# A change to a kernel

A Trainium2 kernel in Tile for eight cores. Each change is traced through the code before it is run; then its result is given, and at the end why.

## The inputs

From the reference program:

~~~python
D_MODEL = 1024
BATCH = 1
SEQ = 512
DEPTH = 1
PLE_DIM = 256
D_FF = 2816
GM_HEADS = 4
GM_HEAD_DIM = 128
GM_WIDTH = GM_HEADS * GM_HEAD_DIM
GM_CHUNK = 128
DN_HEADS = 4
DN_HEAD_DIM = 128
DN_WIDTH = DN_HEADS * DN_HEAD_DIM
DN_CHUNK = 64
N_DIR = 2
CONV_WIDTH = 5
MIX_WIDTH = GM_WIDTH + DN_WIDTH
EPS = 1e-6
SPLITS = (GM_WIDTH, 2 * GM_WIDTH, 2 * GM_WIDTH + 3 * DN_WIDTH, 2 * GM_WIDTH + 4 * DN_WIDTH,
          2 * GM_WIDTH + 4 * DN_WIDTH + N_DIR * DN_HEADS)
IN_COLS = 2 * GM_WIDTH + 4 * DN_WIDTH + 2 * N_DIR * DN_HEADS
kernel_name = 'hybrid_gmlp_gdn_macaron_encoder'
_drawn_inputs = setup_float32
def setup_float32(seed: int = 0) -> dict:
    key = jax.random.key(0)
    ks = jax.random.split(key, 32)
    f32 = jnp.float32
    L = DEPTH
    def nrm(i, shape, scale):
        return jax.random.normal(ks[i], shape, f32) * scale
    def gain(i, shape):
        return 1.0 + nrm(i, shape, 0.05)
    x = nrm(0, (BATCH, SEQ, D_MODEL), 1.0)
    p = nrm(1, (DEPTH, BATCH, SEQ, PLE_DIM), 1.0)
    a_log = jnp.log(jax.random.uniform(ks[13], (L, N_DIR, DN_HEADS), f32, 1.0, 16.0))
    dt = jnp.exp(jax.random.uniform(ks[14], (L, N_DIR, DN_HEADS), f32, math.log(1e-3), math.log(1e-1)))
    dt_bias = dt + jnp.log(-jnp.expm1(-dt))
    return {
        'x': x,
        'p': p,
        'ffn1_norm': gain(2, (L, D_MODEL)),
        'ffn1_w_gate': nrm(3, (L, D_MODEL, D_FF), D_MODEL ** -0.5),
        'ffn1_w_up': nrm(4, (L, D_MODEL, D_FF), D_MODEL ** -0.5),
        'ffn1_w_down': nrm(5, (L, D_FF, D_MODEL), D_FF ** -0.5),
        'mix_norm': gain(6, (L, D_MODEL)),
        'w_in': nrm(7, (L, D_MODEL, IN_COLS), D_MODEL ** -0.5),
        'gm_ln_g': gain(8, (L, GM_HEADS, GM_HEAD_DIM)),
        'gm_ln_b': nrm(9, (L, GM_HEADS, GM_HEAD_DIM), 0.02),
        'gm_ws': nrm(10, (L, GM_HEADS, GM_CHUNK, GM_CHUNK), GM_CHUNK ** -0.5),
        'gm_bs': 1.0 + nrm(11, (L, GM_HEADS, GM_CHUNK), 0.1),
        'dn_conv_w': nrm(12, (L, CONV_WIDTH, 3 * DN_WIDTH), CONV_WIDTH ** -0.5),
        'dn_a_log': a_log,
        'dn_dt_bias': dt_bias,
        'dn_out_norm': gain(15, (L, DN_HEAD_DIM)),
        'w_out': nrm(16, (L, MIX_WIDTH, D_MODEL), MIX_WIDTH ** -0.5),
        'ffn2_norm': gain(17, (L, D_MODEL)),
        'ffn2_w_gate': nrm(18, (L, D_MODEL, D_FF), D_MODEL ** -0.5),
        'ffn2_w_up': nrm(19, (L, D_MODEL, D_FF), D_MODEL ** -0.5),
        'ffn2_w_down': nrm(20, (L, D_FF, D_MODEL), D_FF ** -0.5),
        'ple_proj': nrm(21, (L, PLE_DIM, D_MODEL), PLE_DIM ** -0.5),
        'ple_norm': gain(22, (L, D_MODEL)),
        'ple_gate_norm': gain(23, (L, D_MODEL)),
        'ple_gate_w': nrm(24, (L, D_MODEL, D_MODEL), D_MODEL ** -0.5),
        'ple_gate_b': nrm(25, (L, D_MODEL), 0.02),
        'final_norm': gain(26, (D_MODEL,)),
    }
def setup_float32(seed=0):
    import zlib
    import numpy as np
    out = dict(_drawn_inputs(seed))
    spreads = {}
    factors = {'gm_ln_g': 3.47,
     'gm_ln_b': 8.0,
     'dn_out_norm': 3.674,
     'ffn2_norm': 3.811,
     'ple_norm': 10.168,
     'ple_gate_norm': 25.493,
     'ple_gate_b': 60.864}
    for name, (base, spread) in spreads.items():
        noise = np.random.default_rng([zlib.crc32(name.encode()), seed]).standard_normal(out[name].shape)
        drawn = base * np.exp(spread * noise) if base else spread * noise
        out[name] = __import__('jax').numpy.asarray(drawn.astype(out[name].dtype))
    for name, factor in factors.items():
        out[name] = (out[name] * factor).astype(out[name].dtype)
    return out
def setup_inputs():
    return {k: jnp.asarray(v).astype(jnp.bfloat16) for k, v in setup_float32(0).items()}
~~~

## The kernel

This version passes the check below. Parts that the changes do not touch are left out, as marked.

~~~python
import ml_dtypes
import numpy as np
import concourse.bass as bass
from concourse import mybir
AF = mybir.ActivationFunctionType
OP = mybir.AluOpType
BF = mybir.dt.bfloat16
F32 = mybir.dt.float32
I32 = mybir.dt.int32
GROUPS = [list(range(8))]
EPS = 1e-6
RB_MAGIC = 1597463007.0
def input_shard_spec():
    head = ("core_a", "core_b")
    every = ("core_a", "core_b", "hbm")
    return {
        "x": (None, every, None),
        "p": (None, None, every, None),
        "ffn1_w_gate": (None, None, every),
        "ffn1_w_up": (None, None, every),
        "ffn1_w_down": (None, every, None),
        "ffn2_w_gate": (None, None, every),
# ... lines 23 to 34 left out
        before = (i[:, None] <= i[None, :]) if d == 0 else (i[:, None] >= i[None, :])
# ... lines 36 to 48 left out
        def compact(m):
            return np.concatenate([m[0:64, 0:64], m[64:128, 64:128]], axis=0)
# ... lines 51 to 53 left out
        bts.append(np.concatenate(slots, axis=1))
# ... lines 55 to 62 left out
def kernel(tc, ins, outs):
# ... lines 64 to 68 left out
    NB = tb_np.shape[2]
# ... lines 70 to 72 left out
    tabc = nc.inline_tensor(cf_np, name="tabc")
    def after(dep, on):
        tc.add_manual_dep(
            dep.ins, on.ins.name,
            mybir.DependencyInfo(mybir.DependencyClass.Sync, mybir.DependencyReason.DATA),
            reason="order",
        )
    with tc.sbuf_pool(name="sb", bufs=1) as pool, tc.psum_pool(name="ps", bufs=8) as pp:
        cur = [pool]
        def T(name, shape, dt=BF, tag=None, bufs=None, pl=None):
            kw = {}
            if tag:
                kw = dict(tag=tag, bufs=bufs or 1)
            return (pl or cur[-1]).tile(shape, dt, name=name, **kw)
        def open_pool(name):
            cm = tc.tile_pool(name=name, bufs=1, reuse_waits="tile")
            cur.append(cm.__enter__())
            return cm
        def close_pool(cm):
            cur.pop()
            cm.__exit__(None, None, None)
        def PS(name, dt=F32):
            return pp.tile([128, 512 if dt == F32 else 1024], dt, name=name, tag="bank")
        V, S, G, PE, SY = nc.vector, nc.scalar, nc.gpsimd, nc.tensor, nc.sync
        every0 = [T(f"every0_{i}", [128, 8, 4, 64]) for i in range(2)]
        every1 = [T(f"every1_{i}", [128, 8, 4, 64]) for i in range(2)]
        every2 = every0
        gall = T("gall", [128, 8, 1, 16])
        PIECES = ((0, 4), (4, 2), (6, 2))
        rs1 = [T(f"rs1_{i}", [128, 8, n, 64]) for i, (_, n) in enumerate(PIECES)]
        rs2 = rs1
        yrecv = T("yrecv", [128, 8, 2, 64])
        shared = [*[t[:] for t in every0], *[t[:] for t in every1], gall[:], yrecv[:], *[t[:] for t in rs1]]
        with tc.collective(replica_groups=GROUPS, shared_outs=shared, sems=16) as cc, \
                tc.manual_schedule(engines={mybir.EngineType.Activation, mybir.EngineType.PE, mybir.EngineType.DVE, mybir.EngineType.Pool}):
            sem = iter(cc.sems)
            def gather(out, inp):
                s = next(sem)
                inc = cc.remote_dma_broadcast_einops(out, inp, remote_sem=s, repeat="R p a b -> S p R a b")
                cc.wait_inc(s, inc, acquire=[out])
            def alltoall(out, inp):
                s = next(sem)
                inc = cc.remote_dma_broadcast_einops(out, inp, remote_sem=s, rearrange="R p S a b -> S p R a b")
                cc.wait_inc(s, inc, acquire=[out])
# ... lines 117 to 128 left out
            def load_ffn(g_, u_, d_, which):
                r = []
                if g_ is not None:
                    r.append(SY.dma_start(out=g_[:], in_=ins[f"ffn{which}_w_gate"][0].rearrange("(k p) c -> p k c", p=128)))
                r.append(SY.dma_start(out=u_[:], in_=ins[f"ffn{which}_w_up"][0].rearrange("(k p) c -> p k c", p=128)))
                wd = ins[f"ffn{which}_w_down"][0]
                r.append(SY.dma_start(out=d_[:, 0:2, :], in_=wd[0:256, :].rearrange("(k p) c -> p k c", p=128)))
                r.append(SY.dma_start(out=d_[0:96, 2, :], in_=wd[256:352, :]))
                return r
# ... lines 138 to 147 left out
            LNEXP, EXPTANH, SILU, GELU = "natural_log_exp_and_others", "exp_and_others", "silu_and_others", "gelu_apprx_tanh_and_others"
            table = S.preload_act_table_set
            def newton(v, n, name, iters=2):
# ... lines 151 to 167 left out
                return y
            def rsqrt_act(src, n, scale, name):
                l = T(name + "_l", [128, n], F32)
                S.activation(l[:], src, AF.Ln, bias=epst[:], scale=scale)
                y = T(name + "_y", [128, n], F32)
                S.activation(y[:], l[:], AF.Exp, scale=-0.5)
                return y[:]
            def norm_T(parts, gcol, tag, out, before=None, wait=None, dest=None):
                sq = T("sq" + tag, [128, 8, 64])
                hg = T("hg" + tag, [128, 8, 64], F32)
                pn = PS("pn" + tag)
                def sums(d0, n):
                    for k in range(d0, d0 + n):
                        PE.matmul(pn[:, 0:64], ones[:], sq[:, k, :], start=k == 0, stop=k == 7)
                for i, (hp, d0, n) in enumerate(parts):
                    if before:
                        before(i)
                    if i == 1:
                        sums(*parts[0][1:])
                        if before:
                            before(2)
                    S.activation(sq[:, d0:d0 + n, :].rearrange("p k t -> p (k t)"), hp, AF.Square)
                    V.tensor_tensor(hg[:, d0:d0 + n, :], hp.rearrange("p (k t) -> p k t", k=n),
                                    gcol[:, d0:d0 + n].unsqueeze(2).to_broadcast([128, n, 64]), OP.mult)
                sums(*parts[1][1:])
                if wait:
                    wait()
                y = rsqrt_act(pn[:, 0:64], 64, 1.0 / 1024, "nn" + tag)
                G.tensor_tensor(out[:, 6:8, :], hg[:, 6:8, :], y.unsqueeze(1).to_broadcast([128, 2, 64]), OP.mult)
                r = V.tensor_tensor(out[:, 0:4, :], hg[:, 0:4, :], y.unsqueeze(1).to_broadcast([128, 4, 64]), OP.mult)
                if dest:
                    gather(dest[0][:], out[:, 0:4, :])
                V.tensor_tensor(out[:, 4:6, :], hg[:, 4:6, :], y.unsqueeze(1).to_broadcast([128, 2, 64]), OP.mult)
                if dest:
                    gather(dest[1][:], out[:, 4:8, :])
                return r
            def warm(rhs, n, tag):
                pwm = PS("warm" + tag)
                for i in range(n):
                    PE.matmul(pwm[:, 0:rhs.shape[-1]], ones[:], rhs, start=True, stop=True)
            def hilo(parts, tag):
                hi, lo = T("hi" + tag, [128, 512]), T("lo" + tag, [128, 512])
                for hp, d0, n in parts:
                    cs = slice(d0 * 64, (d0 + n) * 64)
                    S.activation(hi[:, cs], hp, AF.Copy)
                    V.tensor_tensor(lo[:, cs], hp, hi[:, cs], OP.subtract)
                return hi, lo
# ... lines 215 to 217 left out
            for dk in range(8):
                PE.matmul(px[dk // 4][:, dk % 4 * 64:(dk % 4 + 1) * 64], xown[:, dk * 128:(dk + 1) * 128], ident[0:64, 0:64], start=True, stop=True)
            pc0 = PS("pc0", BF)
            PE.transpose(pc0[:, 0:8], c0_r[:], ident[0:8, 0:8])
            col0 = T("col0", [128, 8], F32)
            V.tensor_copy(col0[:], pc0[:, 0:8])
            n0 = T("n0", [128, 8, 64])
            n0op = norm_T([(px[0][:, 0:256], 0, 4), (px[1][:, 0:256], 4, 4)], col0[:], "x", n0, dest=every0)
            table(SILU)
            for dm in load_ffn(None, w1u, w1d, 1):
                after(dm, n0op)
            cols_r = T("cols_r", [40, 128])
            SY.dma_start(out=cols_r[0:8, :], in_=ins["mix_norm"][0].rearrange("(k p) -> k p", p=128))
            SY.dma_start(out=cols_r[8:16, :], in_=ins["ffn2_norm"][0].rearrange("(k p) -> k p", p=128))
            SY.dma_start(out=cols_r[16:24, :], in_=ins["ple_gate_norm"][0].rearrange("(k p) -> k p", p=128))
            SY.dma_start(out=cols_r[24:25, :], in_=ins["dn_out_norm"][0:1, :])
# ... lines 234 to 250 left out
            cf = T("cf", [128, 256], F32)
            ws_r = T("ws_r", [128, 128])
            bs_r = T("bs_r", [1, 128])
            lng, lnb_ = T("lng", [128, 128]), T("lnb", [128, 128])
            pown = T("pown", [64, 256])
            identf = cf[:, 0:128]
            fcol, bcol = tf[:, 0:1], tf[:, 1:2]
            warm(n0[:].rearrange("p k t -> p (k t)"), 7, "0")
            colv = T("colv", [128, 40], F32)
            mixg, ffn2g, pleg, outn = colv[:, 0:8], colv[:, 8:16], colv[:, 16:24], colv[:, 24:25]
            diag = T("diag", [128, 15, 128])
            scf = T("scf", [128, 16], F32)
            ea = T("ea", [128, 8], F32)
            zp = [T(f"zp{j}", [128, 516]) for j in range(3)]
# ... lines 265 to 285 left out
            FFW = ((0, 128), (128, 128), (256, 96))
            def merge_tail(wg, wu, eng, tag, pl):
                wm = T("wm" + tag, [128, 8, 192], pl=pl)
                for o, w_, a, n in ((0, wg, 256, 64), (128, wg, 320, 32), (64, wu, 256, 64), (160, wu, 320, 32)):
                    eng.tensor_copy(wm[:, :, o:o + n], w_[:, :, a:a + n])
                return wm
            def ffn(mov, wg, wu, wd, wm, dests, tag, mid=None):
                hT = T("hT" + tag, [128, 3, 512])
                SG = lambda i: T(f"sg{tag}{i}", [128, 512], F32, tag="sg", bufs=3, pl=pool)
                pgs = [PS(f"pg{tag}{f}") for f in range(2)]
                for kh in range(2):
                    for f in range(2):
                        for k in range(4 * kh, 4 * kh + 4):
                            PE.matmul(pgs[f][:], wg[:, k, f * 128:(f + 1) * 128], mov(k, 0, 8), start=k == 0, stop=k == 7)
                sgs = [SG(0), SG(1)]
                for f in range(2):
                    S.activation(sgs[f][:], pgs[f][:], AF.Silu)
                pA, pB, sA = PS("pA" + tag), PS("pB" + tag), SG(2)
                if mid:
                    mid()
                for k in range(8):
                    PE.matmul(pA[:], wm[:, k, 0:128], mov(k, 0, 8), start=k == 0, stop=k == 7)
                S.activation(sA[64:128, :], pA[0:64, :], AF.Silu)
                V.tensor_tensor(hT[0:64, 2, :], sA[64:128, :], pA[64:128, :], OP.mult)
                for k in range(8):
                    for hf in range(2):
                        PE.matmul(pB[hf * 64:(hf + 1) * 64, 0:256], wm[:, k, 128:192], mov(k, 4 * hf, 4 * hf + 4), start=k == 0, stop=k == 7)
                for hf in range(2):
                    S.activation(sA[hf * 64 + 32:hf * 64 + 64, 0:256], pB[hf * 64:hf * 64 + 32, 0:256], AF.Silu)
                    V.tensor_tensor(hT[64:96, 2, hf * 256:(hf + 1) * 256], sA[hf * 64 + 32:hf * 64 + 64, 0:256], pB[hf * 64 + 32:hf * 64 + 64, 0:256], OP.mult)
                table(LNEXP)
                for f in range(2):
                    pu = PS(f"pu{tag}{f}")
                    for k in range(8):
                        PE.matmul(pu[:], wu[:, k, f * 128:(f + 1) * 128], mov(k, 0, 8), start=k == 0, stop=k == 7)
                    V.tensor_tensor(hT[:, f, :], sgs[f][:], pu[:], OP.mult)
                snds = [T(f"snd{tag}{piece}", [128, 8, n, 64], tag=f"snd{piece}", pl=pool) for piece, (_, n) in enumerate(PIECES)]
                pds = {}
                def down(dk, fs):
                    if dk not in pds:
                        pds[dk] = PS(f"pd{tag}{dk}")
                    for f in fs:
                        m = FFW[f][1]
                        PE.matmul(pds[dk][:], wd[0:m, f, dk * 128:(dk + 1) * 128], hT[0:m, f, :], start=f == 0, stop=f == 1)
                for dk in range(3):
                    down(dk, (0, 2))
                for piece, (d0, n) in enumerate(PIECES):
                    for q in range(n):
                        dk = d0 + q
                        down(dk, (1,) if dk < 3 else (0, 2, 1))
                        src = pds[dk][:].rearrange("p (s t) -> p s t", s=8)
                        if q % 2:
                            ev = S.activation(snds[piece][:, :, q, :], src, AF.Copy)
                        else:
                            V.tensor_copy(snds[piece][:, :, q, :], src)
                    alltoall(dests[piece][:], snds[piece][:])
                return ev
            def reduce_piece(recv, prs, piece):
                d0, n = PIECES[piece]
                pr, o = prs[d0 // 4], (d0 % 4) * 64
                for r in range(8):
                    PE.matmul(pr[:, o:o + n * 64], halfid[:], recv[piece][:, r, :, :].rearrange("p a b -> p (a b)"),
                              start=False, stop=r == 7, skip_group_check=True)
            def reduce_norm(recv, prs, gcol, tag, out, wrhs, nw2, dest):
                parts = [(prs[0][:, 0:256], 0, 4), (prs[1][:, 0:256], 4, 4)]
                norm_T(parts, gcol, tag, out, lambda i: reduce_piece(recv, prs, i),
                       (lambda: warm(wrhs, nw2, "s" + tag)) if nw2 else None, dest)
                return parts
            cur.pop()
            wm1 = merge_tail(w1g, w1u, V, "1", p1pool)
            lastev = ffn(lambda k, a, b: every0[k // 4][:, a:b, k % 4, :], w1g, w1u, w1d, wm1, rs1, "a", setup1)
            close_pool(p1)
            plate = open_pool("plate")
            w2g, w2u, w2d = T("w2g", [128, 8, 352]), T("w2u", [128, 8, 352]), T("w2d", [128, 3, 1024])
            wout, plew, gw = T("wout", [128, 8, 1024]), T("plew", [128, 2, 1024]), T("gw", [128, 8, 1024])
            plen, fin = T("plen", [128, 512]), T("fin", [128, 512])
            gb_r = T("gb_r", [1, 1024])
            cur.append(pool)
            mids = []
            for j, off in ((3, 512), (4, 0)):
                mids.append(SY.dma_start(out=wz[:, j, :, :], in_=wi[:, :, bass.ds(head * 128 + off, 128)]))
            mids.append(SY.dma_start(out=cf[:], in_=tabc[:, :]))
            mids.append(SY.dma_start(out=ws_r[:], in_=ins["gm_ws"][0, 0]))
            mids.append(SY.dma_start(out=bs_r[:], in_=ins["gm_bs"][0]))
            mids.append(SY.dma_start(out=lng[:], in_=ins["gm_ln_g"][0].partition_broadcast(128).rearrange("p o d -> p (o d)")))
            mids.append(SY.dma_start(out=lnb_[:], in_=ins["gm_ln_b"][0].partition_broadcast(128).rearrange("p o d -> p (o d)")))
            mids.append(SY.dma_start(out=pown[:], in_=ins["p"][0, 0]))
            for dm in mids:
                after(dm, lastev)
            pr1 = [PS("pr1a"), PS("pr1b")]
            for dk in range(8):
                PE.matmul(pr1[dk // 4][:, dk % 4 * 64:(dk % 4 + 1) * 64], xown[:, dk * 128:(dk + 1) * 128], ident[0:64, 0:64],
                          start=dk % 4 == 0, stop=False, skip_group_check=True)
            S.activation(ea[:], scf[:, 0:8], AF.Exp)
            n1 = T("n1", [128, 8, 64])
            h1p = reduce_norm(rs1, pr1, mixg, "m", n1, None, 0, every1)
            pw = PS("pw", BF)
            PE.transpose(pw[:, 0:128], ws_r[:], ident)
            pab = PS("pab")
            for hf in range(2):
                for k in range(8):
                    PE.matmul(pab[hf * 64:(hf + 1) * 64, 0:16], n1[:, k, :], wab16[:, k, :], start=k == 0, stop=k == 7)
            ab = T("ab", [128, 16], F32)
            V.tensor_tensor(ab[:, 0:8], pab[:, 0:8], scf[:, 8:16], OP.add)
# ... lines 390 to 401 left out
            ghl = T("ghl", [128, 1, 16])
            V.tensor_copy(ghl[:, 0, :], gv16[:])
            V.tensor_tensor(ghl[64:128, 0, :], gv16[64:128, :], ghl[64:128, 0, :], OP.subtract)
            gather(gall[:], ghl[:])
            table(EXPTANH)
            h1hi, h1lo = hilo(h1p, "1")
            V.tensor_copy(wsT[:], pw[:, 0:128])
            warm(n1[:].rearrange("p k t -> p (k t)"), 3, "1")
            og = T("og", [128, 256], F32)
            pm = open_pool("pm")
            pz = {}
            def zproj(j, ks):
                if j not in pz:
                    pz[j] = [PS(f"pz{j}a"), PS(f"pz{j}b")]
                for k in ks:
                    for hf in range(2):
                        PE.matmul(pz[j][hf][:, 0:256], wz[:, j, k, :], every1[k // 4][:, 4 * hf:4 * hf + 4, k % 4, :], start=k == 0, stop=k == 7)
            def zevac(j):
                r = V.tensor_copy(zp[j][:, 2:258], pz[j][0][:, 0:256])
                S.activation(zp[j][:, 258:514], pz[j][1][:, 0:256], AF.Copy)
                return r
            rows, pcv = [None] * 3, [None] * 3
            def conv(j, cs):
                if pcv[j] is None:
                    pcv[j] = PS(f"pcv{j}")
# ... lines 427 to 431 left out
            def silu2(j):
                rows[j] = T(f"rows{j}", [128, 4, 128])
                tw = T("tw", [128, 512], F32, tag="tw", bufs=2)
                S.activation(tw[:], pcv[j][:], AF.Tanh, scale=0.5)
                V.scalar_tensor_tensor(rows[j][:].rearrange("p c d -> p (c d)"), tw[:], 1.0, pcv[j][:], OP.add, OP.mult)
            def l2(r, nm):
                ss = l2_acts(r, nm)
                return l2_rest(r, nm, ss)
            def l2_acts(r, nm):
                jk = T("l2j" + nm, [128, 128], F32)
                ss = T("l2r" + nm, [128, 4], F32)
                for c in (2, 3):
                    S.activation(jk[:], r[:, c, :], AF.Square, accum_out=ss[:, c:c + 1])
                return ss
            def l2_rest(r, nm, ss):
# ... lines 447 to 452 left out
                return v[:]
            def b4(col4):
                return col4.unsqueeze(2).to_broadcast([128, 4, 128])
            def scale4(out, in_, col4):
                for c in range(4):
                    V.tensor_scalar(out[:, c, :], in_[:, c, :], col4[:, c:c + 1], None, OP.mult)
# ... lines 459 to 501 left out
            def dexp(dst, pe):
                for c in range(4):
                    S.activation(dst[:, c, :], pe[:, c * 128:(c + 1) * 128], AF.Exp, bias=ngc[:, c:c + 1])
# ... lines 505 to 540 left out
            def lev(l):
                return tb[:, 896 + l * 64:896 + (l + 1) * 64].unsqueeze(1).to_broadcast([128, 4, 64])
            D1, D2, D0 = T("D1", [128, 4, 64]), T("D2", [128, 4, 64]), T("D0", [128, 4, 64])
            V.scalar_tensor_tensor(D2[:], DTc[:], -1.0, lev(1), OP.mult, OP.mult)
            V.scalar_tensor_tensor(D1[:], DTc[:], -1.0, lev(0), OP.mult, OP.mult)
            zevac(2)
            V.scalar_tensor_tensor(D0[:], pdb[:, 512:768].rearrange("p (c m) -> p c m", c=4), -1.0, lev(6), OP.mult, OP.mult)
            dexp(DT, pe1)
            zg = T("zg", [128, 256], F32)
            S.activation(zg[:], pzg[:, 0:256], AF.Tanh, scale=0.5)
            V.scalar_tensor_tensor(og[:], zg[:], 1.0, pzg[:, 0:256], OP.add, OP.mult)
            G.tensor_scalar(og[:], og[:], hout[:], None, OP.mult)
            table(GELU)
            pv = PS("pv")
            def f_pv(c):
                for k in range(8):
                    PE.matmul(pv[:, c * 128:(c + 1) * 128], n2h[:, k, 2 * c:2 * c + 2, :].rearrange("p s t -> p (s t)"), wz[:, 3, k, :], start=k == 0, stop=k == 7)
            f_pv(0)
# ... lines 559 to 579 left out
            QKT = T("QKT", [128, 4, 128])
# ... lines 581 to 585 left out
            def bank(nm):
                if nm not in banks:
                    banks[nm] = PS(nm)
                return banks[nm]
            tws = {}
            def f_tw(j):
                rows[j] = T(f"rows{j}", [128, 4, 128])
                tws[j] = T("tw", [128, 512], F32, tag="tw", bufs=2)
                S.activation(tws[j][:], pcv[j][:], AF.Tanh, scale=0.5)
            def f_rows(j):
                V.scalar_tensor_tensor(rows[j][:].rearrange("p c d -> p (c d)"), tws[j][:], 1.0, pcv[j][:], OP.add, OP.mult)
            def f_rv():
                G.tensor_tensor(R[:, :, 0:128], rows[2][:], b4(hbeta[:]), OP.mult)
            def f_gl():
                V.tensor_scalar(hbeta[:], beta, 0.5, None, OP.mult)
                V.tensor_scalar(gl12[:, 2:3], gl[:, 2:3], bcol, None, OP.mult)
                V.tensor_scalar(gl12[:, 3:4], gl[:, 1:2], bcol, None, OP.mult)
                V.scalar_tensor_tensor(gl12[:, 0:1], gl[:, 1:2], fcol, gl12[:, 2:3], OP.mult, OP.add)
                V.scalar_tensor_tensor(gl12[:, 1:2], gl[:, 2:3], fcol, gl12[:, 3:4], OP.mult, OP.add)
            hbeta, gl12 = T("hbeta", [128, 4], F32), T("gl12", [128, 4], F32)
            def f_gv():
                S.activation(gv[:], pv[:, 0:256], AF.Gelu_apprx_tanh)
            def f_pkk():
                for c in range(4):
                    cs = slice(c * 128, (c + 1) * 128)
                    PE.matmul(bank("pkk")[:, cs], knT[:, cs], knT[:, cs], start=True, stop=True)
            def f_d7():
                for c in range(4):
                    PE.transpose(pdb[:, c * 128:(c + 1) * 128], DT7[:, c, :], ident)
                S.activation(D7[:].rearrange("p c m -> p (c m)"), pdb[:, 0:512], AF.Copy)
            def f_n7():
                V.scalar_tensor_tensor(N7[:], bank("pkk")[:].rearrange("p (c m) -> p c m", c=4), -1.0, D7[:], OP.mult, OP.mult)
            def f_stats():
                for c in range(2):
                    bst = T(f"bst{c}", [128, 6], F32)
                    V.bn_stats(bst[:], gv[:, c * 128:(c + 1) * 128])
                    V.bn_aggr(mv[:, c, :], bst[:])
                V.tensor_scalar(lr[:], mv[:, :, 1], EPS, None, OP.add)
                G.tensor_tensor(lr[:], lr[:], nhalf[:, 0:2], OP.pow)
            def f_ln():
                for c in range(2):
                    V.tensor_scalar(vt[:, c, :], gv[:, c * 128:(c + 1) * 128], mv[:, c, 0:1], lr[:, c:c + 1], OP.subtract, OP.mult)
                G.tensor_tensor(vt[:], vt[:], lng[:].unsqueeze(1).to_broadcast([128, 2, 128]), OP.mult)
                G.tensor_tensor(vln[:], vt[:], lnb_[:].unsqueeze(1).to_broadcast([128, 2, 128]), OP.add)
            def f_puu(ks):
                for k in ks:
                    PE.matmul(bank("puu")[:, 0:256], wz[:, 4, k, :], n2h[:, k, :, :], start=k == 0, stop=k == 7)
            def f_kd():
                V.tensor_scalar(kdf[:], kd[:], fcol, None, OP.mult)
                V.tensor_scalar(kdb[:], kd[:], bcol, None, OP.mult)
            qs = {}
            def f_qa():
                jk = T("l2jq", [128, 128], F32)
                ss = qs["ss"] = T("l2rq", [128, 4], F32)
                for c in range(4):
                    S.activation(jk[:], rows[1][:, c, :], AF.Square, accum_out=ss[:, c:c + 1])
            def f_qb():
                ss, v = qs["ss"], T("l2vq", [128, 4], F32)
                V.tensor_scalar(ss[:], ss[:], 4 * EPS, None, OP.add)
                G.tensor_tensor(v[:], ss[:], nhalf[:], OP.pow)
                qs["rq"] = v[:]
            def f_qn():
                V.tensor_scalar(rqs[:], qs["rq"], 128.0 ** -0.5, None, OP.mult)
                scale4(dQ, idq, rqs[:])
                V.tensor_tensor(rqe[:], rqs[:], eG, OP.mult)
            def zevac_s(j):
                for hf in range(2):
                    S.activation(zp[j][:, 2 + 256 * hf:258 + 256 * hf], pz[j][hf][:, 0:256], AF.Copy)
            def f_pq():
                for c in range(4):
                    PE.matmul(bank("pq")[:, c * 128:(c + 1) * 128], rows[1][:, c, :], dQ[:, c, :], start=True, stop=True)
                S.activation(qnT[:], bank("pq")[:], AF.Copy)
            def f_pqk():
                for c in range(4):
                    cs = slice(c * 128, (c + 1) * 128)
                    PE.matmul(bank("pqk")[:, cs], knT[:, cs], qnT[:, cs], start=True, stop=True)
                V.tensor_tensor(QKT[:], bank("pqk")[:].rearrange("p (c m) -> p c m", c=4), DT[:], OP.mult)
            def z1(*ks):
                return lambda: zproj(1, ks)
            def call(f, *a):
                return lambda: f(*a)
            fa = {2: (z1(0, 1), f_kd, f_gl),
                  3: (z1(4, 5), call(f_rows, 2), f_rv),
                  4: (call(conv, 1, (0, 1)), f_n7),
                  5: (call(f_puu, range(4)), call(f_rows, 1)),
                  6: (f_stats,)}
            fb = {2: (z1(2, 3), f_gv, call(f_tw, 2)),
                  3: (z1(6, 7), call(zevac_s, 1), f_pkk, f_d7),
                  4: (call(conv, 1, (2, 3)), call(f_tw, 1)),
                  5: (call(f_puu, range(4, 8)), f_qa),
                  6: (f_qb,)}
            CH = ((0, 3), (1, 2))
            hvs = [slice(hf * 64, (hf + 1) * 64) for hf in range(2)]
            XY = [XY1[:, :, 0:4:3, :], XY1[:, :, 1:3, :]]
            for l in range(2, 7):
                P = [None, None]
                p2s = [None, None]
# ... lines 683 to 692 left out
                for s_ in range(2):
# ... lines 694 to 701 left out
                    if l < 6:
                        V.tensor_tensor(XYn[:], p24, XY[s_], OP.add)
                    else:
                        V.tensor_tensor(XYn[:, 1], p24[:, 1], XY[s_][:, 1], OP.add)
                    XY[s_] = XYn[:]
                for fn in fb[l]:
                    fn()
            f_qn()
            tRs, ZTs = [None, None], [None, None]
            for s_ in range(2):
                pt = PS(f"pt{s_}")
                pZ = PS(f"pZ{s_}")
                PE.matmul(pZ[:, 0:256], ident, idq[:, 0:2, :].rearrange("p c m -> p (c m)"), start=True, stop=False, skip_group_check=True)
                for i, c in enumerate(CH[s_]):
                    for hs in hvs:
# ... lines 717 to 722 left out
                if s_ == 0:
                    V.tensor_copy(ZT[:].rearrange("p c m -> p (c m)"), pZ[:, 0:256])
                    S.activation(tR[:].rearrange("p c d -> p (c d)"), pt[:], AF.Copy)
                else:
                    S.activation(ZT[:].rearrange("p c m -> p (c m)"), pZ[:, 0:256], AF.Copy)
                    V.tensor_copy(tR[:].rearrange("p c d -> p (c d)"), pt[:])
            f_ln()
            un = [T(f"un{s_}", [128, 2, 2, 128]) for s_ in range(2)]
            for s_ in range(2):
                pu = PS(f"sol{s_}")
                for i in range(2):
                    PE.matmul(pu[:, i * 256:(i + 1) * 256], ZTs[s_][:, i, :], tRs[s_][:, i, :], start=True, stop=True)
                if s_ == 0:
                    S.activation(un[s_][:].rearrange("p c j d -> p (c j d)"), pu[:], AF.Copy)
                else:
                    V.tensor_copy(un[s_][:].rearrange("p c j d -> p (c j d)"), pu[:])
            f_pq()
            for c in range(4):
                S.activation(dE[:, c, :], idq[:, c, :], AF.Copy, scale=rqe[:, c:c + 1])
            where = {0: (0, 0), 3: (0, 1), 1: (1, 0), 2: (1, 1)}
            def uc(c):
                return un[where[c][0]][:, where[c][1], 0, :]
            def nwc(c):
                return un[where[c][0]][:, where[c][1], 1, :]
            pst = PS("pst")
            PE.matmul(pst[:, 0:128], kdf[:, 0, :], uc(0), start=True, stop=False)
# ... lines 749 to 752 left out
            AT = T("AT", [128, 2, 128])
# ... lines 754 to 761 left out
            def step(nm, i, s_in, cf_, cb_):
                ps_ = PS(nm)
                o = ps_[:, 0:128]
                PE.matmul(o, kdf[:, cf_, :], uc(cf_), start=True, stop=False)
                PE.matmul(o, kdb[:, cb_, :], uc(cb_), start=False, stop=False)
                PE.matmul(o, AT[:, i, :], s_in[:], start=False, stop=True)
                so = T(nm + "s", [128, 128])
                S.activation(so[:], o, AF.Copy)
                return so
            s2 = step("st2", 0, s1, 1, 2)
            pQ = PS("pQ")
            QF, QB = T("QF", [128, 3, 128]), T("QB", [128, 3, 128])
            for c in (1, 2, 0, 3):
                cs = slice(c * 128, (c + 1) * 128)
                PE.matmul(pQ[:, cs], rows[1][:, c, :], dE[:, c, :], start=True, stop=False)
                PE.matmul(pQ[:, cs], nwc(c), QKT[:, c, :], start=False, stop=True)
            psv = PS("psv")
            for c in range(2):
                cs = slice(c * 128, (c + 1) * 128)
                PE.matmul(psv[:, cs], vln[:, c, :], wsT[:], start=True, stop=False)
                PE.matmul(psv[:, cs], onerow[:], bs_r[:], start=False, stop=True)
            V.tensor_scalar(QF[:].rearrange("p c m -> p (c m)"), pQ[:, 128:512], fcol, None, OP.mult)
            s3 = step("st3", 1, s2, 2, 1)
            V.tensor_scalar(QB[:].rearrange("p c m -> p (c m)"), pQ[:, 0:384], bcol, None, OP.mult)
            poi, poo = PS("poi"), PS("poo")
            for c in (1, 2):
                cs = slice((c - 1) * 128, c * 128)
                PE.matmul(poi[:, cs], uc(c), QKT[:, c, :], start=True, stop=False)
                PE.matmul(poi[:, cs], (s1 if c == 1 else s2)[:], QF[:, c - 1, :], start=False, stop=False)
                PE.matmul(poi[:, cs], (s2 if c == 1 else s1)[:], QB[:, c, :], start=False, stop=True)
            for i, c in enumerate((0, 3)):
                cs = slice(i * 128, (i + 1) * 128)
                PE.matmul(poo[:, cs], uc(c), QKT[:, c, :], start=True, stop=False)
                PE.matmul(poo[:, cs], s3[:], QB[:, 0, :] if c == 0 else QF[:, 2, :], start=False, stop=True)
            V.tensor_tensor(ysend[:, bass.ds(dirn * 4, 4), 1, :], gu[:].rearrange("p (s t) -> p s t", s=4),
                            psv[:, 0:256].rearrange("p (s t) -> p s t", s=4), OP.mult)
            V.tensor_copy(ysend[:, 2:6, 0, :], poi[:, 0:256].rearrange("p (s t) -> p s t", s=4))
            S.activation(ysend[:].rearrange("p (c e) j t -> p c e j t", e=2)[:, 0:4:3, :, 0, :],
                         poo[:, 0:256].rearrange("p (c e t) -> p c e t", c=2, e=2), AF.Copy)
            table(LNEXP)
            alltoall(yrecv[:], ysend[:])
            close_pool(pm)
            pf = open_pool("pf")
            late = []
            late.append(SY.dma_start(out=wout[:], in_=ins["w_out"][0].rearrange("(k p) c -> p k c", p=128)))
            late += load_ffn(w2g, w2u, w2d, 2)
            late.append(SY.dma_start(out=plew[:], in_=ins["ple_proj"][0].rearrange("(k p) c -> p k c", p=128)))
            late.append(SY.dma_start(out=gw[:], in_=ins["ple_gate_w"][0].rearrange("(k p) c -> p k c", p=128)))
# ... lines 810 to 842 left out
            V.tensor_tensor(ydn[:].rearrange("p h t -> p (h t)"), oog[:], orr, OP.mult)
            def wo(part, i):
                for dk in range(4 * i, 4 * i + 4):
                    for kt in range(4 * part, 4 * part + 4):
                        rhs = ygm[:, kt, :] if kt < 4 else ydn[:, kt - 4, :]
                        PE.matmul(ph[i][:, dk % 4 * 64:(dk % 4 + 1) * 64], wout[:, kt, dk * 128:(dk + 1) * 128], rhs,
                                  start=False, stop=kt == 7, skip_group_check=True)
            wo(0, 0)
            wo(0, 1)
            n2 = T("n2", [128, 8, 64])
            php = [(ph[0][:, 0:256], 0, 4), (ph[1][:, 0:256], 4, 4)]
            norm_T(php, ffn2g, "f", n2, lambda i: wo(1, i) if i < 2 else None, dest=every2)
            table(SILU)
            h2hi, h2lo = hilo(php, "2")
            warm(n2[:].rearrange("p k t -> p (k t)"), 7, "2")
            ej, es = T("er_j", [128, 512], F32), T("er_s", [128, 1], F32)
            S.activation(ej[:], pe_[:], AF.Square, accum_out=es[:])
            pes = PS("pes")
            PE.matmul(pes[:, 0:1], cf[:, 128:256], es[:], start=True, stop=True)
            ev, er = T("er_v", [128, 1], F32), T("er_y", [128, 1], F32)
            V.tensor_scalar(ev[:], pes[:, 0:1], 1.0 / 1024, EPS, OP.mult, OP.add)
            G.tensor_tensor(er[:], ev[:], nhalf[:, 0:1], OP.pow)
            eh = T("eh", [128, 512], F32)
            V.tensor_scalar(eh[:], pe_[:], er[:], 0.5, OP.mult, OP.mult)
            G.tensor_tensor(eh[:], eh[:], plen[:], OP.mult)
            ffn(lambda k, a, b: every2[k // 4][:, a:b, k % 4, :], w2g, w2u, w2d, wm2, rs2, "b")
            pr2 = [PS("pr2a"), PS("pr2b")]
            for i in range(2):
                PE.matmul(pr2[i][:, 0:256], ident, h2hi[:, i * 256:(i + 1) * 256], start=True, stop=False, skip_group_check=True)
                PE.matmul(pr2[i][:, 0:256], ident, h2lo[:, i * 256:(i + 1) * 256], start=False, stop=False, skip_group_check=True)
            n3 = T("n3", [128, 8, 64])
            h3p = reduce_norm(rs2, pr2, pleg, "p", n3, h2hi[:], 4, None)
            table(EXPTANH)
            h3hi, h3lo = hilo(h3p, "3")
            pgt, ph3 = [PS("pgta"), PS("pgtb")], [PS("ph3a"), PS("ph3b")]
            def gate(i):
                for k in range(8):
                    for hf in range(2):
                        PE.matmul(pgt[i][hf * 64:(hf + 1) * 64, 0:256], n3[:, k, :], gw[:, k, hf * 512 + i * 256:hf * 512 + (i + 1) * 256], start=k == 0, stop=False)
                for hf in range(2):
                    PE.matmul(pgt[i][hf * 64:(hf + 1) * 64, 0:256], onerow[:, 0:64], gb_r[:, hf * 512 + i * 256:hf * 512 + (i + 1) * 256], start=False, stop=True)
# ... lines 884 to 921 left out
~~~

## The check

Each version is built for the chip and then run in the instruction-level simulator with its race detector on. The run must end, and the outputs must be finite and agree with the reference within bounds. A version can fail by a data race, a semaphore race, a deadlock, NaN or inf, wrong values, a read of memory that it has not written, or a refusal by the build. The simulator fills memory that was never written with NaN and refuses most reads of bytes that still belong to an earlier tile. Tile gives a tile its slot at its first write; tiles of one tag take their slots in the order in which the code first writes them, while other ready work may be reordered; a deadlock over slots is found when the kernel is built.

## Change 1, to the kernel above

~~~diff
--- before.py
+++ after.py
@@ -222,7 +222,7 @@
             col0 = T("col0", [128, 8], F32)
             V.tensor_copy(col0[:], pc0[:, 0:8])
             n0 = T("n0", [128, 8, 64])
-            n0op = norm_T([(px[0][:, 0:256], 0, 4), (px[1][:, 0:256], 4, 4)], col0[:], "x", n0, dest=every0)
+            n0op = norm_T([(px[0][:, 0:256], 0, 4), (px[1][:, 0:256], 4, 4)], col0[:], "x", n0, dest=every0, wait=lambda: warm(ones[:], 12, "j"))
             table(SILU)
             for dm in load_ffn(None, w1u, w1d, 1):
                 after(dm, n0op)
@@ -255,7 +255,7 @@
             pown = T("pown", [64, 256])
             identf = cf[:, 0:128]
             fcol, bcol = tf[:, 0:1], tf[:, 1:2]
-            warm(n0[:].rearrange("p k t -> p (k t)"), 7, "0")
+            warm(n0[:].rearrange("p k t -> p (k t)"), 5, "0")
             colv = T("colv", [128, 40], F32)
             mixg, ffn2g, pleg, outn = colv[:, 0:8], colv[:, 8:16], colv[:, 16:24], colv[:, 24:25]
             diag = T("diag", [128, 15, 128])
@@ -301,8 +301,6 @@
                 for f in range(2):
                     S.activation(sgs[f][:], pgs[f][:], AF.Silu)
                 pA, pB, sA = PS("pA" + tag), PS("pB" + tag), SG(2)
-                if mid:
-                    mid()
                 for k in range(8):
                     PE.matmul(pA[:], wm[:, k, 0:128], mov(k, 0, 8), start=k == 0, stop=k == 7)
                 S.activation(sA[64:128, :], pA[0:64, :], AF.Silu)
@@ -314,6 +312,8 @@
                     S.activation(sA[hf * 64 + 32:hf * 64 + 64, 0:256], pB[hf * 64:hf * 64 + 32, 0:256], AF.Silu)
                     V.tensor_tensor(hT[64:96, 2, hf * 256:(hf + 1) * 256], sA[hf * 64 + 32:hf * 64 + 64, 0:256], pB[hf * 64 + 32:hf * 64 + 64, 0:256], OP.mult)
                 table(LNEXP)
+                if mid:
+                    mid()
                 for f in range(2):
                     pu = PS(f"pu{tag}{f}")
                     for k in range(8):
@@ -348,9 +348,9 @@
                               start=False, stop=r == 7, skip_group_check=True)
             def reduce_norm(recv, prs, gcol, tag, out, wrhs, nw2, dest):
                 parts = [(prs[0][:, 0:256], 0, 4), (prs[1][:, 0:256], 4, 4)]
-                norm_T(parts, gcol, tag, out, lambda i: reduce_piece(recv, prs, i),
-                       (lambda: warm(wrhs, nw2, "s" + tag)) if nw2 else None, dest)
-                return parts
+                r = norm_T(parts, gcol, tag, out, lambda i: reduce_piece(recv, prs, i),
+                           (lambda: warm(wrhs, nw2, "s" + tag)) if nw2 else None, dest)
+                return parts, r
             cur.pop()
             wm1 = merge_tail(w1g, w1u, V, "1", p1pool)
             lastev = ffn(lambda k, a, b: every0[k // 4][:, a:b, k % 4, :], w1g, w1u, w1d, wm1, rs1, "a", setup1)
@@ -364,12 +364,6 @@
             mids = []
             for j, off in ((3, 512), (4, 0)):
                 mids.append(SY.dma_start(out=wz[:, j, :, :], in_=wi[:, :, bass.ds(head * 128 + off, 128)]))
-            mids.append(SY.dma_start(out=cf[:], in_=tabc[:, :]))
-            mids.append(SY.dma_start(out=ws_r[:], in_=ins["gm_ws"][0, 0]))
-            mids.append(SY.dma_start(out=bs_r[:], in_=ins["gm_bs"][0]))
-            mids.append(SY.dma_start(out=lng[:], in_=ins["gm_ln_g"][0].partition_broadcast(128).rearrange("p o d -> p (o d)")))
-            mids.append(SY.dma_start(out=lnb_[:], in_=ins["gm_ln_b"][0].partition_broadcast(128).rearrange("p o d -> p (o d)")))
-            mids.append(SY.dma_start(out=pown[:], in_=ins["p"][0, 0]))
             for dm in mids:
                 after(dm, lastev)
             pr1 = [PS("pr1a"), PS("pr1b")]
@@ -378,9 +372,16 @@
                           start=dk % 4 == 0, stop=False, skip_group_check=True)
             S.activation(ea[:], scf[:, 0:8], AF.Exp)
             n1 = T("n1", [128, 8, 64])
-            h1p = reduce_norm(rs1, pr1, mixg, "m", n1, None, 0, every1)
-            pw = PS("pw", BF)
-            PE.transpose(pw[:, 0:128], ws_r[:], ident)
+            h1p, n1op = reduce_norm(rs1, pr1, mixg, "m", n1, n0[:].rearrange("p k t -> p (k t)"), 3, every1)
+            nmid = len(mids)
+            mids.append(SY.dma_start(out=cf[:], in_=tabc[:, :]))
+            mids.append(SY.dma_start(out=ws_r[:], in_=ins["gm_ws"][0, 0]))
+            mids.append(SY.dma_start(out=bs_r[:], in_=ins["gm_bs"][0]))
+            mids.append(SY.dma_start(out=lng[:], in_=ins["gm_ln_g"][0].partition_broadcast(128).rearrange("p o d -> p (o d)")))
+            mids.append(SY.dma_start(out=lnb_[:], in_=ins["gm_ln_b"][0].partition_broadcast(128).rearrange("p o d -> p (o d)")))
+            mids.append(SY.dma_start(out=pown[:], in_=ins["p"][0, 0]))
+            for dm in mids[nmid:]:
+                after(dm, n1op)
             pab = PS("pab")
             for hf in range(2):
                 for k in range(8):
@@ -405,8 +406,7 @@
             gather(gall[:], ghl[:])
             table(EXPTANH)
             h1hi, h1lo = hilo(h1p, "1")
-            V.tensor_copy(wsT[:], pw[:, 0:128])
-            warm(n1[:].rearrange("p k t -> p (k t)"), 3, "1")
+            warm(n1[:].rearrange("p k t -> p (k t)"), 5, "1")
             og = T("og", [128, 256], F32)
             pm = open_pool("pm")
             pz = {}
@@ -546,10 +546,6 @@
             zevac(2)
             V.scalar_tensor_tensor(D0[:], pdb[:, 512:768].rearrange("p (c m) -> p c m", c=4), -1.0, lev(6), OP.mult, OP.mult)
             dexp(DT, pe1)
-            zg = T("zg", [128, 256], F32)
-            S.activation(zg[:], pzg[:, 0:256], AF.Tanh, scale=0.5)
-            V.scalar_tensor_tensor(og[:], zg[:], 1.0, pzg[:, 0:256], OP.add, OP.mult)
-            G.tensor_scalar(og[:], og[:], hout[:], None, OP.mult)
             table(GELU)
             pv = PS("pv")
             def f_pv(c):
@@ -622,14 +618,19 @@
                     V.bn_aggr(mv[:, c, :], bst[:])
                 V.tensor_scalar(lr[:], mv[:, :, 1], EPS, None, OP.add)
                 G.tensor_tensor(lr[:], lr[:], nhalf[:, 0:2], OP.pow)
-            def f_ln():
+            def f_ln_v():
                 for c in range(2):
                     V.tensor_scalar(vt[:, c, :], gv[:, c * 128:(c + 1) * 128], mv[:, c, 0:1], lr[:, c:c + 1], OP.subtract, OP.mult)
+            def f_ln_g():
                 G.tensor_tensor(vt[:], vt[:], lng[:].unsqueeze(1).to_broadcast([128, 2, 128]), OP.mult)
                 G.tensor_tensor(vln[:], vt[:], lnb_[:].unsqueeze(1).to_broadcast([128, 2, 128]), OP.add)
             def f_puu(ks):
                 for k in ks:
                     PE.matmul(bank("puu")[:, 0:256], wz[:, 4, k, :], n2h[:, k, :, :], start=k == 0, stop=k == 7)
+            def f_ws():
+                pw = PS("pw", BF)
+                PE.transpose(pw[:, 0:128], ws_r[:], ident)
+                S.activation(wsT[:], pw[:, 0:128], AF.Copy)
             def f_kd():
                 V.tensor_scalar(kdf[:], kd[:], fcol, None, OP.mult)
                 V.tensor_scalar(kdb[:], kd[:], bcol, None, OP.mult)
@@ -664,16 +665,16 @@
                 return lambda: zproj(1, ks)
             def call(f, *a):
                 return lambda: f(*a)
-            fa = {2: (z1(0, 1), f_kd, f_gl),
+            fa = {2: (z1(0, 1), f_kd),
                   3: (z1(4, 5), call(f_rows, 2), f_rv),
-                  4: (call(conv, 1, (0, 1)), f_n7),
-                  5: (call(f_puu, range(4)), call(f_rows, 1)),
-                  6: (f_stats,)}
+                  4: (f_pkk, f_d7),
+                  5: (call(conv, 1, (2, 3)), f_n7),
+                  6: (call(f_puu, range(4, 8)), call(f_tw, 1), call(f_rows, 1))}
             fb = {2: (z1(2, 3), f_gv, call(f_tw, 2)),
-                  3: (z1(6, 7), call(zevac_s, 1), f_pkk, f_d7),
-                  4: (call(conv, 1, (2, 3)), call(f_tw, 1)),
-                  5: (call(f_puu, range(4, 8)), f_qa),
-                  6: (f_qb,)}
+                  3: (z1(6, 7), call(zevac_s, 1)),
+                  4: (call(conv, 1, (0, 1)), f_stats),
+                  5: (call(f_puu, range(4)), f_ws),
+                  6: (f_qa,)}
             CH = ((0, 3), (1, 2))
             hvs = [slice(hf * 64, (hf + 1) * 64) for hf in range(2)]
             XY = [XY1[:, :, 0:4:3, :], XY1[:, :, 1:3, :]]
@@ -706,7 +707,6 @@
                     XY[s_] = XYn[:]
                 for fn in fb[l]:
                     fn()
-            f_qn()
             tRs, ZTs = [None, None], [None, None]
             for s_ in range(2):
                 pt = PS(f"pt{s_}")
@@ -726,7 +726,9 @@
                 else:
                     S.activation(ZT[:].rearrange("p c m -> p (c m)"), pZ[:, 0:256], AF.Copy)
                     V.tensor_copy(tR[:].rearrange("p c d -> p (c d)"), pt[:])
-            f_ln()
+            f_qb()
+            f_ln_v()
+            f_qn()
             un = [T(f"un{s_}", [128, 2, 2, 128]) for s_ in range(2)]
             for s_ in range(2):
                 pu = PS(f"sol{s_}")
@@ -737,8 +739,9 @@
                 else:
                     V.tensor_copy(un[s_][:].rearrange("p c j d -> p (c j d)"), pu[:])
             f_pq()
-            for c in range(4):
-                S.activation(dE[:, c, :], idq[:, c, :], AF.Copy, scale=rqe[:, c:c + 1])
+            G.tensor_tensor(dE[:], idq[:], b4(rqe[:]), OP.mult)
+            f_ln_g()
+            f_gl()
             where = {0: (0, 0), 3: (0, 1), 1: (1, 0), 2: (1, 1)}
             def uc(c):
                 return un[where[c][0]][:, where[c][1], 0, :]
@@ -769,10 +772,10 @@
                 S.activation(so[:], o, AF.Copy)
                 return so
             s2 = step("st2", 0, s1, 1, 2)
-            pQ = PS("pQ")
+            pQa, pQb = PS("pQa"), PS("pQb")
             QF, QB = T("QF", [128, 3, 128]), T("QB", [128, 3, 128])
-            for c in (1, 2, 0, 3):
-                cs = slice(c * 128, (c + 1) * 128)
+            for c, pQ, i in ((1, pQa, 0), (2, pQa, 1), (0, pQb, 0), (3, pQb, 1)):
+                cs = slice(i * 128, (i + 1) * 128)
                 PE.matmul(pQ[:, cs], rows[1][:, c, :], dE[:, c, :], start=True, stop=False)
                 PE.matmul(pQ[:, cs], nwc(c), QKT[:, c, :], start=False, stop=True)
             psv = PS("psv")
@@ -780,9 +783,11 @@
                 cs = slice(c * 128, (c + 1) * 128)
                 PE.matmul(psv[:, cs], vln[:, c, :], wsT[:], start=True, stop=False)
                 PE.matmul(psv[:, cs], onerow[:], bs_r[:], start=False, stop=True)
-            V.tensor_scalar(QF[:].rearrange("p c m -> p (c m)"), pQ[:, 128:512], fcol, None, OP.mult)
+            V.tensor_scalar(QF[:, 0:2, :].rearrange("p c m -> p (c m)"), pQa[:, 0:256], fcol, None, OP.mult)
+            V.tensor_scalar(QB[:, 1:3, :].rearrange("p c m -> p (c m)"), pQa[:, 0:256], bcol, None, OP.mult)
             s3 = step("st3", 1, s2, 2, 1)
-            V.tensor_scalar(QB[:].rearrange("p c m -> p (c m)"), pQ[:, 0:384], bcol, None, OP.mult)
+            S.activation(QB[:, 0, :], pQb[:, 0:128], AF.Copy, scale=bcol)
+            S.activation(QF[:, 2, :], pQb[:, 128:256], AF.Copy, scale=fcol)
             poi, poo = PS("poi"), PS("poo")
             for c in (1, 2):
                 cs = slice((c - 1) * 128, c * 128)
@@ -798,8 +803,12 @@
             V.tensor_copy(ysend[:, 2:6, 0, :], poi[:, 0:256].rearrange("p (s t) -> p s t", s=4))
             S.activation(ysend[:].rearrange("p (c e) j t -> p c e j t", e=2)[:, 0:4:3, :, 0, :],
                          poo[:, 0:256].rearrange("p (c e t) -> p c e t", c=2, e=2), AF.Copy)
+            alltoall(yrecv[:], ysend[:])
+            zg = T("zg", [128, 256], F32)
+            S.activation(zg[:], pzg[:, 0:256], AF.Tanh, scale=0.5)
+            V.scalar_tensor_tensor(og[:], zg[:], 1.0, pzg[:, 0:256], OP.add, OP.mult)
+            G.tensor_scalar(og[:], og[:], hout[:], None, OP.mult)
             table(LNEXP)
-            alltoall(yrecv[:], ysend[:])
             close_pool(pm)
             pf = open_pool("pf")
             late = []
@@ -851,27 +860,28 @@
             wo(0, 1)
             n2 = T("n2", [128, 8, 64])
             php = [(ph[0][:, 0:256], 0, 4), (ph[1][:, 0:256], 4, 4)]
-            norm_T(php, ffn2g, "f", n2, lambda i: wo(1, i) if i < 2 else None, dest=every2)
+            norm_T(php, ffn2g, "f", n2, lambda i: wo(1, i) if i < 2 else None, dest=every2, wait=lambda: warm(h1hi[:], 4, "sf"))
             table(SILU)
             h2hi, h2lo = hilo(php, "2")
-            warm(n2[:].rearrange("p k t -> p (k t)"), 7, "2")
-            ej, es = T("er_j", [128, 512], F32), T("er_s", [128, 1], F32)
-            S.activation(ej[:], pe_[:], AF.Square, accum_out=es[:])
-            pes = PS("pes")
-            PE.matmul(pes[:, 0:1], cf[:, 128:256], es[:], start=True, stop=True)
-            ev, er = T("er_v", [128, 1], F32), T("er_y", [128, 1], F32)
-            V.tensor_scalar(ev[:], pes[:, 0:1], 1.0 / 1024, EPS, OP.mult, OP.add)
-            G.tensor_tensor(er[:], ev[:], nhalf[:, 0:1], OP.pow)
+            warm(n2[:].rearrange("p k t -> p (k t)"), 6, "2")
             eh = T("eh", [128, 512], F32)
-            V.tensor_scalar(eh[:], pe_[:], er[:], 0.5, OP.mult, OP.mult)
-            G.tensor_tensor(eh[:], eh[:], plen[:], OP.mult)
-            ffn(lambda k, a, b: every2[k // 4][:, a:b, k % 4, :], w2g, w2u, w2d, wm2, rs2, "b")
+            def ple_norm():
+                ej, es = T("er_j", [128, 512], F32), T("er_s", [128, 1], F32)
+                S.activation(ej[:], pe_[:], AF.Square, accum_out=es[:])
+                pes = PS("pes")
+                PE.matmul(pes[:, 0:1], cf[:, 128:256], es[:], start=True, stop=True)
+                ev, er = T("er_v", [128, 1], F32), T("er_y", [128, 1], F32)
+                V.tensor_scalar(ev[:], pes[:, 0:1], 1.0 / 1024, EPS, OP.mult, OP.add)
+                G.tensor_tensor(er[:], ev[:], nhalf[:, 0:1], OP.pow)
+                V.tensor_scalar(eh[:], pe_[:], er[:], 0.5, OP.mult, OP.mult)
+                G.tensor_tensor(eh[:], eh[:], plen[:], OP.mult)
+            ffn(lambda k, a, b: every2[k // 4][:, a:b, k % 4, :], w2g, w2u, w2d, wm2, rs2, "b", ple_norm)
             pr2 = [PS("pr2a"), PS("pr2b")]
             for i in range(2):
                 PE.matmul(pr2[i][:, 0:256], ident, h2hi[:, i * 256:(i + 1) * 256], start=True, stop=False, skip_group_check=True)
                 PE.matmul(pr2[i][:, 0:256], ident, h2lo[:, i * 256:(i + 1) * 256], start=False, stop=False, skip_group_check=True)
             n3 = T("n3", [128, 8, 64])
-            h3p = reduce_norm(rs2, pr2, pleg, "p", n3, h2hi[:], 4, None)
+            h3p, _ = reduce_norm(rs2, pr2, pleg, "p", n3, h2hi[:], 4, None)
             table(EXPTANH)
             h3hi, h3lo = hilo(h3p, "3")
             pgt, ph3 = [PS("pgta"), PS("pgtb")], [PS("ph3a"), PS("ph3b")]
~~~

### Trace

1. The diff, in order.
 - n0 `norm_T`: `wait` adds `warm(ones[:], 12, "j")`, one bank; `warm "0"` 7→5.
 - `ffn`: `mid()` moves from before the `pA` matmuls to after `table(LNEXP)`.
 - `reduce_norm` returns `(parts, r)`; six loads (`cf`, `ws_r`, `bs_r`, `lng`, `lnb_`, `pown`) move after it, tied to `n1op`; its `warm` gets `n0` x 3.
 - The `pw` transpose and `wsT` copy become `f_ws`; `warm "1"` 3→5.
 - The `zg`/`og` block moves from before `table(GELU)` to after the `yrecv` exchange, so bank `pzg` is held longer.
 - `f_ln` splits into `f_ln_v` and `f_ln_g`.
 - `fa`/`fb` are reordered: `f_gl` leaves `fa[2]`, `f_qb` leaves `fb[6]`, and `f_pkk`, `f_d7`, `f_n7`, `conv`, `f_tw`, `f_rows`, `f_stats`, `f_puu`, `f_qa` shift.
 - `f_qn` moves after the `ZT`/`tR` evacuation; `dE` becomes one Pool multiply; `f_gl()` is called after `f_ln_g()`.
 - `pQ` splits into `pQa` and `pQb`; two of the QF/QB pieces go to ScalarE.
 - Norm "f" gets a `warm`; the PLE norm becomes `ple_norm`, run as `mid` of the second `ffn`; `h3p, _` unpacks.

2. The first norm. `wait` runs after `sums(*parts[1][1:])`, so `pn` is already written. `warm` takes `rhs.shape[-1]` = 128 columns, 512 bytes of a 2 KiB bank, each matmul with start and stop. `ones` is already read by `sums`. Closed.

3. `reduce_norm` returning a pair: both callers unpack, `h1p, n1op =` and `h3p, _ =`. `norm_T` ends in `return r`, the VectorE multiply. `n0` as warm operand was written long before in the same outer pool. Closed.

4. Moved loads. Does a reader now precede them? `ws_r` is read by `f_ws` in `fb[5]`; `bs_r` in the `psv` matmuls; `lng` and `lnb_` in `f_ln_g`; `pown` in unseen lines; `cf` through `identf` and in `pes`. In the old order these loads followed the first `ffn`, hence also `setup1`, so `setup1` cannot be reading them in program order. Unseen readers close behind `n1` would be in code that is left out (lines 390 to 401); the printed readers follow.

5. Second `ffn` with `mid=ple_norm`. `ej`, `es`, `pes`, `ev`, `er` are each written before being read, and `eh` is written by `V.tensor_scalar(eh[:], pe_[:], er[:], ...)` before the Pool multiply. Banks at that point: `pe_`, `pgs` two, `pA`, `pB`, `pes`; six of eight in the most pessimistic count, with other unseen holders not countable. Square is filler in every table set. Pool touches only `ev`, `nhalf`, `er`, `eh`, `plen`, all in SBUF.

6. `pQa`/`pQb`. Trip c=1 fills `pQa[0:128]`, c=2 `pQa[128:256]`, c=0 `pQb[0:128]`, c=3 `pQb[128:256]`. `QF[:, 0:2]` gets c=1,2 and `QF[:, 2]` gets c=3; `QB[:, 1:3]` gets c=1,2 and `QB[:, 0]` gets c=0. Readers use `QF[:, c - 1]`, `QB[:, c]`, `QB[:, 0]` and `QF[:, 2]`. All six slices match. ScalarE reading PSUM with a [128,1] scale is legal.

7. `dE` on Pool: `dE`, `idq`, `rqe` are SBUF tiles, and `b4` gives [128,4,128]. `rqe` is written in `f_qn`, now called before. `f_qn` reads `qs["rq"]`, set by `f_qb`, which is called just above; `f_qb` needs `qs["ss"]` from `f_qa` in `fb[6]`, which reads `rows[1]` written by `f_rows(1)` in `fa[6]`. Order holds.

8. The level loop, l = 2..6, `fa[l]` being ahead of `fb[l]` by the names, its call being in left-out lines. `conv(1,(0,1))` in `fb[4]` follows `zevac_s(1)` in `fb[3]`; `conv(1,(2,3))` in `fa[5]`; `f_tw(1)` and `f_rows(1)` in `fa[6]`. `f_pkk`, `f_d7` in `fa[4]`, `f_n7` in `fa[5]`. `f_puu(0..3)` in `fb[5]`, `(4..7)` in `fa[6]`, so k=0 opens and k=7 closes. `f_stats` in `fb[4]` follows `f_gv` in `fb[2]`. These keep producer before consumer.

9. `f_gl`. Old `fa[2]` was `(z1(0, 1), f_kd, f_gl)`; new is `(z1(0, 1), f_kd)`. What does it write? `V.tensor_scalar(hbeta[:], beta, 0.5, None, OP.mult)` and then the `gl12` columns. Who reads `hbeta`? `f_rv`: `G.tensor_tensor(R[:, :, 0:128], rows[2][:], b4(hbeta[:]), OP.mult)`, and `f_rv` is still in `fa[3]`, so it runs at l = 3. `f_gl()` now runs after the loop, after `un`, `f_pq`, `dE` and `f_ln_g`.

10. Is there another writer of `hbeta` before l = 3? The tile is created by `hbeta, gl12 = T("hbeta", [128, 4], F32), T("gl12", [128, 4], F32)` after the definition of `f_gl`, and `T` only allocates. The printed lines after it hold just the one write, in `f_gl`. Left-out lines 683 to 692 and 694 to 701 lie in the loop; a second write of the same 0.5·beta there would make the one in `f_gl` pointless. So the l = 3 Pool multiply reads 128 x 4 fp32 values with no earlier write.

11. Could scheduling rescue it? Pool and DVE are in the `manual_schedule` engine set, and dependencies follow traced order: with the read traced first, the later write becomes a write-after-read, placed behind the read. Moreover the tile has no slot before its first write, so the read addresses nothing that belongs to `hbeta`. `gl12` fares better: its printed write precedes its likely readers near `AT`, whose lines are left out.

12. The `pzg` hold. Its bank now stays occupied from before the loop until the VectorE multiply into `og` behind the Tanh after the exchange. With eight slots, the peak in the loop depends on `p2s` and left-out banks, so a shortage cannot be counted from the printed lines. Tanh there runs before `table(LNEXP)` with the GELU set loaded, as `f_tw` already does. `og` is written before the left-out readers after `close_pool(pm)`.

13. Weighing. A bank shortage through `pzg` is possible but not countable. The `hbeta` read in `f_rv` ahead of its only printed write is certain on every schedule: the engine would meet never-written bytes, seen either as a refused read or as NaN passing into `R`. The unwritten read comes first, before NaN reaches an output. The forecast is a failure by a read of memory never written.

Verdict before the run: it reads memory that it has not written, or goes out of bounds (chance of passing: 3 in 100).

### Result

The version read memory that it had not written, or went out of bounds.

~~~text
concourse.bass_interp.WorkerFailure: Worker process crashed during simulation: 1 (exit code 1), 2 (exit code 1), 3 (exit code 1), 4 (exit code 1), 5 (exit code 1), 6 (exit code 1), 7 (exit code 1), 8 (exit code 1)
Worker 1 raised RuntimeError: Attempt to read data for sbuf tensor hbeta_863 (id: 137) accessed memory that's uninitialized
(The other workers' errors are in this exception's `raised`, and on stderr.)
~~~

## Trying a fix

Step 9 found this fault. Worker 1's `hbeta_863` is the tile `hbeta`, which `f_rv` reads at l = 3. A repair has to supply its write by l = 2; a separate `f_hb` in `fa[2]` does so and leaves the `gl12` columns deferred.

~~~diff
--- before.py
+++ after.py
@@ -593,6 +593,7 @@
             def f_rv():
                 G.tensor_tensor(R[:, :, 0:128], rows[2][:], b4(hbeta[:]), OP.mult)
+            def f_hb():
+                V.tensor_scalar(hbeta[:], beta, 0.5, None, OP.mult)
             def f_gl():
-                V.tensor_scalar(hbeta[:], beta, 0.5, None, OP.mult)
                 V.tensor_scalar(gl12[:, 2:3], gl[:, 2:3], bcol, None, OP.mult)
                 V.tensor_scalar(gl12[:, 3:4], gl[:, 1:2], bcol, None, OP.mult)
@@ -666,5 +667,5 @@
             def call(f, *a):
                 return lambda: f(*a)
-            fa = {2: (z1(0, 1), f_kd),
+            fa = {2: (z1(0, 1), f_kd, f_hb),
                   3: (z1(4, 5), call(f_rows, 2), f_rv),
                   4: (f_pkk, f_d7),
~~~

The write of `hbeta` is traced at l = 2, ahead of `f_rv` at l = 3, as in the passing kernel. The patch adds no tile and no bank, and the failing version had already got past the build, so the longer hold of `pzg` is unlikely to deadlock. What remains is a fault hidden behind the first: left-out lines may read `gl12`, `gu` or `rqe` too early, or `setup1` may need a different table set. That risk looks small. Chance of passing: 84 in 100.

The patched version passed the check.

The run confirms that writing `hbeta` in `fa[2]`, ahead of `f_rv`, is enough under the check, though the patched version was not run on a chip. The patch cures the fault and adds no other ordering; it gives up only the late place of the `hbeta` write. The try's "A repair has to supply its write by l = 2" is too strict: by the code, any place in the loop ahead of `f_rv` serves, such as just before it in `fa[3]` (not run). The feared early reads of `gl12`, `gu` or `rqe` and a table fault in `setup1` did not show.

## Why change 1 failed

The rule that decides is the checker's, shown in the message: an ordinary read of never-written SBUF memory, such as this one, is refused. Before the change, `f_gl` in `fa[2]` protected the read by standing one level ahead of `f_rv`. The message does not name the instruction; `f_rv` is the only printed reader. By the code, a run on a chip would give wrong values too: `R[:, :, 0:128]` would be scaled by whatever bytes lay there instead of half of `beta` (not run).

The trace in hindsight. The forecast was right. Steps 9 and 10 decided it.

Step 8 holds for the entries it lists, but it passed over the l = 3 entry `f_rv`, whose operand `hbeta` was no longer written ahead of it, as step 9 then showed.

Step 11 is not borne out in "the read addresses nothing that belongs to `hbeta`": the message reports a read of the tensor `hbeta` itself, at memory not yet written.

Step 10 rested partly on the unseen loop lines 683 to 692 and 694 to 701; the message settles that no write there came in time. Step 8 took the order of `fa` before `fb` from names, and step 4 left the moved loads' readers in lines 390 to 401 open. Step 12 left the bank held by `pzg` uncounted; the patched version holds it just as long and passed, so it does no harm under the check.

To carry over. When a helper that writes several tiles is moved later in a schedule for one of them, list every tile it writes and find the first reader of each; here `hbeta` was needed at l = 3 although the move was harmless for `gl12`.
